# A change to a kernel

A Trainium2 kernel in Tile. Each change is traced through the code before it is run; then its result is given, and at the end why.

## The inputs

From the reference program:

~~~python
D_MODEL = 2048
BATCH = 1
SEQ = 256
DEPTH = 2
ATTN_HEADS = 8
QK_DIM = 64
V_DIM = 2 * QK_DIM
QK_WIDTH = ATTN_HEADS * 2 * QK_DIM
ATTN_WIDTH = ATTN_HEADS * V_DIM
Q_BLOCK = 128
ROPE_THETA = 10000.0
LRU_WIDTH = D_MODEL - ATTN_WIDTH
LRU_BLOCKS = 8
LRU_BLOCK = LRU_WIDTH // LRU_BLOCKS
LRU_CONV = 4
LRU_C = 8.0
D_FF = 3 * D_MODEL
FFN_CONV = 3
IN_WIDTH = 2 * QK_WIDTH + ATTN_WIDTH + 2 * LRU_WIDTH
EPS = 1e-6
kernel_name = "hymba_diffattn_rglru_convffn_trunk"
_drawn_inputs = setup_inputs
def setup_inputs(seed: int = 0) -> dict:
    key = jax.random.key(seed)
    ks = jax.random.split(key, 24)
    f32 = jnp.float32
    n = lambda k, shp, s: jax.random.normal(k, shp, f32) * s
    x = jax.random.normal(ks[0], (BATCH, SEQ, D_MODEL), f32)
    offs = jax.random.randint(ks[1], (BATCH, 1), 0, 1024, dtype=jnp.int32)
    positions = (offs + jnp.arange(SEQ, dtype=jnp.int32)[None, :]).astype(jnp.int32)
    u = jax.random.uniform(ks[2], (DEPTH, LRU_WIDTH), f32, minval=0.9, maxval=0.999)
    a0 = u ** (1.0 / LRU_C)
    lru_lambda = jnp.log(a0) - jnp.log1p(-a0)
    return {
        "x": x,
        "positions": positions,
        "attn_norm": 1.0 + n(ks[3], (DEPTH, D_MODEL), 0.02),
        "w_in": n(ks[4], (DEPTH, D_MODEL, IN_WIDTH), D_MODEL ** -0.5),
        "lambda_q1": n(ks[5], (DEPTH, QK_DIM), 0.1),
        "lambda_k1": n(ks[6], (DEPTH, QK_DIM), 0.1),
        "lambda_q2": n(ks[7], (DEPTH, QK_DIM), 0.1),
        "lambda_k2": n(ks[8], (DEPTH, QK_DIM), 0.1),
        "subln": 1.0 + n(ks[9], (DEPTH, V_DIM), 0.02),
        "lru_conv_w": n(ks[10], (DEPTH, LRU_CONV, LRU_WIDTH), LRU_CONV ** -0.5),
        "lru_conv_b": n(ks[11], (DEPTH, LRU_WIDTH), 0.01),
        "gate_a_w": n(ks[12], (DEPTH, LRU_BLOCKS, LRU_BLOCK, LRU_BLOCK), LRU_BLOCK ** -0.5),
        "gate_a_b": n(ks[13], (DEPTH, LRU_BLOCKS, LRU_BLOCK), 0.01),
        "gate_x_w": n(ks[14], (DEPTH, LRU_BLOCKS, LRU_BLOCK, LRU_BLOCK), LRU_BLOCK ** -0.5),
        "gate_x_b": n(ks[15], (DEPTH, LRU_BLOCKS, LRU_BLOCK), 0.01),
        "lru_lambda": lru_lambda,
        "lru_norm": 1.0 + n(ks[16], (DEPTH, LRU_WIDTH), 0.02),
        "w_out": n(ks[17], (DEPTH, D_MODEL, D_MODEL), D_MODEL ** -0.5),
        "mlp_norm": 1.0 + n(ks[18], (DEPTH, D_MODEL), 0.02),
        "w_up": n(ks[19], (DEPTH, D_MODEL, 2 * D_FF), D_MODEL ** -0.5),
        "ffn_conv_w": n(ks[20], (DEPTH, FFN_CONV, 2 * D_FF), FFN_CONV ** -0.5),
        "ffn_conv_b": n(ks[21], (DEPTH, 2 * D_FF), 0.01),
        "w_down": n(ks[22], (DEPTH, D_FF, D_MODEL), D_FF ** -0.5),
        "final_norm": 1.0 + n(ks[23], (D_MODEL,), 0.02),
    }
def setup_inputs(seed=0):
    import zlib
    import numpy as np
    out = dict(_drawn_inputs(seed))
    spreads = {}
    factors = {'subln': 4.165,
     'gate_a_b': 22.355,
     'gate_x_b': 8.0,
     'lru_norm': 3.698,
     'mlp_norm': 3.228,
     'ffn_conv_b': 5.909,
     'final_norm': 8.202}
    for name, (base, spread) in spreads.items():
        noise = np.random.default_rng([zlib.crc32(name.encode()), seed]).standard_normal(out[name].shape)
        drawn = base * np.exp(spread * noise) if base else spread * noise
        out[name] = __import__('jax').numpy.asarray(drawn.astype(out[name].dtype))
    for name, factor in factors.items():
        out[name] = (out[name] * factor).astype(out[name].dtype)
    return out
~~~

## The kernel

This version passes the check below. Parts that the changes do not touch are left out, as marked.

~~~python
import math
from contextlib import ExitStack
import concourse.bass as bass
import concourse.tile as tile
from concourse import mybir
from concourse._compat import with_exitstack
F32 = mybir.dt.float32
F32R = mybir.dt.float32r
I32 = mybir.dt.int32
AF = mybir.ActivationFunctionType
ALU = mybir.AluOpType
AX = mybir.AxisListType
P = 128
D_MODEL = 2048
SEQ = 256
DEPTH = 2
HEADS = 8
QK_DIM = 64
V_DIM = 128
LRU = 1024
LT = LRU // P
D_FF = 6144
EPS = 1e-6
KD = D_MODEL // P
NPAIR = KD // 2
NPH = D_FF // P // 2
UB = 16
U_IN = 40
U_OUT = 16
U_UP = 96
U_DN = 48
U_LAYER = U_IN + U_OUT + U_UP + U_DN
C_LCW, C_LCB, C_GB, C_LAM, C_LN, C_LRU = 0, 32, 40, 56, 64, 72
C_AN, C_MN, C_SUB, C_FCW, C_FCB, C_LAYER = 72, 88, 104, 105, 393, 489
C_FN = DEPTH * C_LAYER
C_ALL = C_FN + 16
K_ID, K_MASK, K_INVF, K_SIGN, K_ALL = 0, 128, 256, 257, 258
LAM_INIT = [0.8 - 0.6 * math.exp(-0.3 * l) for l in range(DEPTH)]
TWO_PI = 2.0 * math.pi
# ... lines 40 to 42 left out
MAGIC = 12582912.0
TURNS = 4096.0
SB = 8
RUN = 16
HI_SHARE = 0.65
FIRST = 4
FINE = 2
LEAD = 4
FULL = (0, 1)
HI_LEAD = 5
LO_LEAD = 4
RAW_BUFS = 3
HI_BUFS = 7
LO_BUFS = 6
@with_exitstack
def trunk_kernel(ctx: ExitStack, tc: tile.TileContext, w, x, gains, pos, cst, kc, lamv, gw, out):
    nc = tc.nc
    pe, act, dve, pool, sync = nc.tensor, nc.scalar, nc.vector, nc.gpsimd, nc.sync
    const = ctx.enter_context(tc.tile_pool(name="const", bufs=1))
    rawp = ctx.enter_context(tc.tile_pool(name="raw", bufs=RAW_BUFS))
    hip = ctx.enter_context(tc.tile_pool(name="hi", bufs=HI_BUFS))
    lop = ctx.enter_context(tc.tile_pool(name="lo", bufs=LO_BUFS))
    xhp = ctx.enter_context(tc.tile_pool(name="xh", bufs=KD))
    actp = ctx.enter_context(tc.tile_pool(name="actp", bufs=24))
    t2 = ctx.enter_context(tc.tile_pool(name="t2", bufs=8))
    t1 = ctx.enter_context(tc.tile_pool(name="t1", bufs=3))
    rp = ctx.enter_context(tc.tile_pool(name="rp", bufs=1))
    sm = ctx.enter_context(tc.tile_pool(name="sm", bufs=16))
    ps_main = ctx.enter_context(tc.tile_pool(name="ps_main", bufs=2, space=bass.MemoryType.PSUM))
    ps_sc = ctx.enter_context(tc.tile_pool(name="ps_sc", bufs=1, space=bass.MemoryType.PSUM))
    ps_t = ctx.enter_context(tc.tile_pool(name="ps_t", bufs=2, space=bass.MemoryType.PSUM))
    def tmp2(name):
        return t2.tile([P, 2, SEQ + 3], F32, tag="t2", name=name)[:, :, 0:SEQ]
    def tmp1(name, n=SEQ):
        return t1.tile([P, SEQ], F32, tag="t1", name=name)[:, 0:n]
    def small(name, n):
        return sm.tile([P, 16], F32, tag="sm", name=name)[:, 0:n]
    gain_sb = const.tile([P, 2 * KD], F32, name="gain_sb")
    cst_sb = const.tile([P, C_ALL], F32, name="cst_sb")
    kc_sb = const.tile([P, K_ALL], F32, name="kc_sb")
    lam_sb = t2.tile([P, 2, SEQ + 3], F32, tag="t2", name="lam_sb").rearrange("p a b -> p (a b)")[
        :, 0:DEPTH * 4 * QK_DIM
    ]
    pos_sb = t1.tile([P, SEQ], I32, tag="t1", name="pos_sb")
    x_sb = [const.tile([P, 2, SEQ], F32, name=f"x{i}") for i in range(NPAIR)]
    trig_sb = const.tile([P, 2, SEQ], F32, name="trig_sb")
    ones = const.tile([P, 1], F32, name="ones")
    mones = const.tile([P, 1], F32, name="mones")
    mhalf = const.tile([P, 2], F32, name="mhalf")
    half_sb = const.tile([P, 1], F32, name="half_sb")
    hb_sb = const.tile([P, DEPTH, 2 * LT], F32, name="hb_sb")
    sp2_sb = const.tile([P, DEPTH, LT], F32, name="sp2_sb")
    decay_sb = const.tile([P, DEPTH, LT], F32, name="decay_sb")
    gsub_sb = const.tile([P, DEPTH], F32, name="gsub_sb")
    nlam_sb = const.tile([P, DEPTH], F32, name="nlam_sb")
    ident = kc_sb[:, K_ID:K_ID + P]
    def ccol(l, c, n=1):
        at = l * C_LRU + c if c < C_LRU else (DEPTH - 1) * C_LRU + l * (C_LAYER - C_LRU) + c
        return cst_sb[:, at:at + n]
    raw_t, hi_t, lo_t = {}, {}, {}
    half_unit = UB * P // 2
    PROJECTED = [(0, i) for i in range(NPAIR) if i not in FULL]
# ... lines 105 to 109 left out
    for l in range(DEPTH):
        b = l * U_LAYER
        if l == 0:
# ... lines 113 to 116 left out
            order = [4, 5, 20, *range(6, 16), 21, 22, 23]
        else:
            order = [*range(0, 8)]
            for quarter in range(4):
                order += [16 + quarter, 8 + 2 * quarter, 9 + 2 * quarter]
            order += [20, 21, 22, 23]
        order += [*range(24, U_IN)]
        for half, i in PROJECTED:
            order += [U_IN + 8 * h + i for h in ((0, 1) if half is None else (half,))]
        order += [*range(U_IN + U_OUT, U_LAYER)]
        stream += [[(b + i, slice(0, UB * P))] for i in order]
    n_units = len(stream)
    state = {"load": 0, "hi": 0, "lo": 0, "blk": 0, "at": 0, "seq": 0, "side": 0}
    def new_raw(v):
        raw_t[v] = rawp.tile([P, UB * P], F32, tag="raw", name=f"raw{v}")
        return raw_t[v]
    def load_to(u):
        while state["load"] <= min(u, n_units - 1):
            v = state["load"]
            raw, at = new_raw(v), 0
            for unit, cols in stream[v]:
                n = cols.stop - cols.start
                sync.dma_start(out=raw[:, at:at + n], in_=w[unit, :, cols])
                at += n
            state["load"] += 1
    n_split = n_units * UB // SB
    def raw_part(v):
        ru, part = divmod(v, UB // SB)
        return raw_t[ru][:, part * SB * P:(part + 1) * SB * P]
    def hi_to(u):
        while state["hi"] <= min(u, n_split - 1):
            v = state["hi"]
            hi_t[v] = hip.tile([P, SB * P], F32R, tag="hi", name=f"hi{v}")
            act.activation(out=hi_t[v], in_=raw_part(v), func=AF.Copy)
            state["hi"] += 1
    def lo_to(u):
        while state["lo"] <= min(u, n_split - 1):
            v = state["lo"]
            lo_t[v] = lop.tile([P, SB * P], F32R, tag="lo", name=f"lo{v}")
            dve.tensor_tensor(out=lo_t[v], in0=raw_part(v), in1=hi_t[v].bitcast(F32), op=ALU.subtract)
            if (v + 1) % (UB // SB) == 0:
                raw_t.pop(v // (UB // SB))
            state["lo"] += 1
    deferred = []
    def defer(n, fn):
        state["seq"] += 1
        deferred.append((state["blk"] + n, state["seq"], fn))
    def steps(*pairs):
        for n, fn in pairs:
            defer(n, fn)
    def run_due(everything=False):
        while True:
            due = [d for d in deferred if everything or d[0] <= state["blk"]]
            if not due:
                return
            d = min(due, key=lambda e: e[0])
            deferred.remove(d)
            d[2]()
    def passed(blocks):
        state["blk"] += blocks
    def next_blocks(n, timed=True):
        b = state["at"]
        u, s = divmod(b, SB)
        if s == 0:
# ... lines 181 to 183 left out
            hi_to(u + HI_LEAD)
        elif s == SB // 2:
            lo_to(u + LO_LEAD)
            load_to(state["lo"] // (UB // SB) + RAW_BUFS - 1)
        state["at"] += n
        if timed:
            run_due()
            passed(n)
        return hi_t[u][:, s * P:(s + n) * P], lo_t[u][:, s * P:(s + n) * P]
    def narrow_group(dst, table, keys):
        last = len(keys) - 1
        for i, key in enumerate(keys):
            wh, wl = next_blocks(1)
            o = table[key]
            pe.matmul(out=dst, lhsT=wh, rhs=o[:, 0], start=(i == 0), stop=False)
            pe.matmul(out=dst, lhsT=wh, rhs=o[:, 1], start=False, stop=False)
            pe.matmul(out=dst, lhsT=wl, rhs=o[:, 0], start=False, stop=(i == last))
    def wide_items(bank, table, keys, first=True, last=True):
        end = len(keys) - 1
        return [(bank, table, key, first and i == 0, last and i == end) for i, key in enumerate(keys)]
    def runs(items):
        for i in range(0, len(items), RUN):
            run(items[i:i + RUN])
    def run(items):
        sides = (0, 1) if state["side"] == 0 else (1, 0)
        state["side"] = sides[1]
        taken = []
        for side in sides:
            for i, (dst, table, key, first, last) in enumerate(items):
                if side == sides[0]:
                    taken.append(next_blocks(1, timed=False))
                run_due()
                if side == 0:
                    o = table[key].rearrange("p a b -> p (a b)")
                else:
                    dst, o = dst[:, 0:SEQ], table[key][:, 0]
                pe.matmul(
                    out=dst, lhsT=taken[i][side], rhs=o, start=first and side == sides[0],
                    stop=last and side == sides[1], skip_group_check=True,
                )
                passed(HI_SHARE if side == 0 else 1.0 - HI_SHARE)
    def evacuate(pb, dst, wait=0):
        def second_halves():
            act.activation(out=dst, in_=pb[:, :, SEQ:], func=AF.Copy)
        def first_halves():
            dve.tensor_tensor(out=dst, in0=pb[:, :, 0:SEQ], in1=dst, op=ALU.add)
        steps((wait + 1, second_halves), (wait + 4, first_halves))
    def single(name):
        return banks(name)[:, 0]
    def banks(name):
        return ps_main.tile([P, 2, 512], F32, tag="main", name=name)
    def tbank(name, n=512):
        return ps_t.tile([P, 512], F32, tag="t", name=name)[:, 0:n]
    xh = {}
    def split_high(pool_, tag, name, src, scale):
        t = pool_.tile([P, 2, SEQ], F32R, tag=tag, name=name)
        act.activation(out=t[:, 0], in_=src, func=AF.Copy, scale=scale)
        return t
    def split_low(t, src, scale):
        dve.scalar_tensor_tensor(
            out=t[:, 1], in0=src, scalar=scale, in1=t[:, 0].bitcast(F32), op0=ALU.mult, op1=ALU.subtract
        )
    class Sums:
        def __init__(self, name, width):
            self.name, self.width, self.n = name, width, 0
        def add(self, sq):
            if self.n == 0:
                self.acc = rp.tile([P, 2, SEQ], F32, tag="acc", name=f"acc_{self.name}", bufs=1)
                self.kept = sq
            elif self.n == 1:
                dve.tensor_tensor(out=self.acc, in0=self.kept, in1=sq, op=ALU.add)
                self.kept = None
            else:
                dve.tensor_tensor(out=self.acc, in0=self.acc, in1=sq, op=ALU.add)
            self.n += 1
        def fold(self):
            dve.tensor_tensor(out=self.acc[:, 0], in0=self.acc[:, 0], in1=self.acc[:, 1], op=ALU.add)
        def total(self):
            ps = tbank(f"ss_{self.name}", 2)
            for tb in range(2):
                pe.matmul(
                    out=ps[:, tb:tb + 1], lhsT=self.acc[:, 0, tb * P:(tb + 1) * P], rhs=ones, start=True, stop=True
                )
            self.column([ps[:, 0:1], ps[:, 1:2]])
        def column(self, sums):
            v = small(f"v_{self.name}", 2)
            for tb in range(2):
                dve.tensor_scalar(
                    out=v[:, tb:tb + 1], in0=sums[tb], scalar1=1.0 / self.width, scalar2=EPS, op0=ALU.mult, op1=ALU.add
                )
            self.col = rp.tile([P, 2], F32, tag=f"col_{self.name[0]}", name=f"col_{self.name}", bufs=2)
            pool.tensor_tensor(out=self.col, in0=v, in1=mhalf, op=ALU.pow)
        def spread(self):
            pb = tbank(f"rb_{self.name}", SEQ)
            for tb in range(2):
                pe.matmul(
                    out=pb[:, tb * P:(tb + 1) * P], lhsT=self.col[:, tb:tb + 1].to_broadcast([P, P]), rhs=ident,
                    start=True, stop=True,
                )
            return pb
        def to_row(self):
            pb = self.spread()
            self.row = rp.tile([P, SEQ], F32, tag=f"row_{self.name[0]}", name=f"row_{self.name}", bufs=1)
            act.activation(out=self.row, in_=pb, func=AF.Copy)
        def finish(self, start):
            steps((start, self.fold), (start + 8, self.total), (start + 17, self.to_row))
        def row2(self):
            return self.row.unsqueeze(1).to_broadcast([P, 2, SEQ])
    def setup_tables():
        n, f = tmp2("turns"), tmp2("rest")
        ang, many = tmp1("ang"), tmp1("many")
        def twice(t):
            return t.unsqueeze(1).to_broadcast([P, 2, SEQ])
        def angle():
            dve.tensor_copy(out=many, in_=pos_sb)
            dve.tensor_scalar(out=ang, in0=many, scalar1=kc_sb[:, K_INVF:K_INVF + 1], scalar2=None, op0=ALU.mult)
        def coarse():
            pool.tensor_scalar(
                out=many, in0=ang, scalar1=1.0 / (TWO_PI * TURNS), scalar2=MAGIC, op0=ALU.mult, op1=ALU.add
            )
            pool.tensor_scalar(out=many, in0=many, scalar1=1.0, scalar2=-MAGIC, op0=ALU.mult, op1=ALU.add)
        def less_coarse():
            for c in (C1, C2):
                dve.scalar_tensor_tensor(
                    out=ang, in0=many, scalar=-c * TURNS, in1=ang, op0=ALU.mult, op1=ALU.add
                )
        def turns():
            for i, quarter in enumerate((0.25, 0.0)):
                pool.tensor_scalar(
                    out=n[:, i], in0=ang, scalar1=1.0 / TWO_PI, scalar2=quarter, op0=ALU.mult, op1=ALU.add
                )
            for c in (MAGIC, -MAGIC):
                pool.tensor_scalar(out=n, in0=n, scalar1=1.0, scalar2=c, op0=ALU.mult, op1=ALU.add)
        def reduced():
            dve.scalar_tensor_tensor(out=f, in0=n, scalar=-C1, in1=twice(ang), op0=ALU.mult, op1=ALU.add)
            for count, c in ((n, C2), (n, C3), (twice(many), C3 * TURNS)):
                dve.scalar_tensor_tensor(out=f, in0=count, scalar=-c, in1=f, op0=ALU.mult, op1=ALU.add)
            pool.tensor_scalar(
                out=f[:, 0], in0=f[:, 0], scalar1=1.0, scalar2=0.25 * TWO_PI, op0=ALU.mult, op1=ALU.add
            )
        def mirrored(side):
            pool.tensor_scalar(out=n, in0=f, scalar1=-1.0, scalar2=side * math.pi, op0=ALU.mult, op1=ALU.add)
        def folded(side):
            dve.tensor_tensor(out=f, in0=f, in1=n, op=ALU.min if side > 0 else ALU.max)
        def sines():
            act.activation(out=trig_sb, in_=f, func=AF.Sin)
        def signed():
            dve.tensor_scalar(
                out=trig_sb[:, 1], in0=trig_sb[:, 1], scalar1=kc_sb[:, K_SIGN:K_SIGN + 1], scalar2=None, op0=ALU.mult
            )
        steps(
            (0, angle), (8, coarse), (24, less_coarse), (30, turns), (50, reduced), (64, lambda: mirrored(1)),
            (76, lambda: folded(1)), (84, lambda: mirrored(-1)), (96, lambda: folded(-1)), (104, sines), (120, signed),
        )
    def setup_decay():
        def both(c, n):
            return cst_sb[:, 0:DEPTH * C_LRU].rearrange("p (l c) -> p l c", l=DEPTH)[:, :, c:c + n]
        def vec(name):
            return small(name, DEPTH * LT).rearrange("p (l c) -> p l c", l=DEPTH)
        lam = both(C_LAM, LT)
        e, z, z2, q = (vec(name) for name in ("e", "z", "z2", "q"))
        def exps():
            act.activation(out=e, in_=lam, func=AF.Abs)
            act.activation(out=e, in_=e, func=AF.Exp, scale=-1.0)
        def argument():
            dve.tensor_scalar(out=z, in0=e, scalar1=2.0, scalar2=None, op0=ALU.add)
            dve.reciprocal(out=z, in_=z)
            dve.tensor_mul(out=z, in0=z, in1=e)
            dve.tensor_mul(out=z2, in0=z, in1=z)
            dve.tensor_scalar(out=q, in0=z2, scalar1=1.0 / 19.0, scalar2=None, op0=ALU.mult)
        def terms(a, b):
            for i in range(a, b, -1):
                dve.scalar_tensor_tensor(
                    out=q, in0=q, scalar=1.0 / (2 * i + 1), in1=z2, op0=ALU.add, op1=ALU.mult
                )
        def close():
            dve.scalar_tensor_tensor(out=q, in0=q, scalar=1.0, in1=z, op0=ALU.add, op1=ALU.mult)
            dve.tensor_scalar(out=e, in0=lam, scalar1=-2.0, scalar2=0.0, op0=ALU.mult, op1=ALU.max)
            dve.scalar_tensor_tensor(out=sp2_sb, in0=q, scalar=4.0, in1=e, op0=ALU.mult, op1=ALU.add)
            dve.tensor_scalar(out=decay_sb, in0=sp2_sb, scalar1=-2.0, scalar2=None, op0=ALU.mult)
            dve.tensor_scalar(out=hb_sb, in0=both(C_GB, 2 * LT), scalar1=0.5, scalar2=None, op0=ALU.mult)
        steps((0, exps), (6, argument), (12, lambda: terms(8, 4)), (16, lambda: terms(4, 0)), (20, close))
    def setup_lambda():
        s = small("s", 2 * DEPTH)
        pairs = lam_sb.rearrange("p (m t b) -> p m t b", t=2, b=QK_DIM)
        def dots():
            pr = tmp2("pr")[:, 0].rearrange("p (m b) -> p m b", b=QK_DIM)
            dve.tensor_tensor(out=pr, in0=pairs[:, :, 0], in1=pairs[:, :, 1], op=ALU.mult)
            dve.reduce_sum(out=s, in_=pr, axis=AX.X)
        def exps():
            act.activation(out=s, in_=s, func=AF.Exp)
# ... lines 375 to 381 left out
                dve.tensor_scalar(
                    out=gsub_sb[:, l:l + 1], in0=ccol(l, C_SUB), scalar1=1.0 - LAM_INIT[l], scalar2=None,
                    op0=ALU.mult,
                )
        steps((0, dots), (8, exps), (16, close))
    mixed = {}
    pair = {}
    def lru_front(l, j):
        i = j % 2
        if i == 0:
            pair.clear()
            for name in ("gl", "th", "bx"):
                pair[name] = actp.tile([P, 2, SEQ], F32, tag="a", name=f"{name}{l}_{j}")
            pair["xc"] = tmp2(f"xc{l}_{j}")
        both = dict(pair)
        xc, gl = both["xc"][:, i], both["gl"][:, i]
        xg = t2.tile([P, 2, SEQ + 3], F32, tag="t2", name=f"xg{l}_{j}")
        xs, body = xg[:, 0], xg[:, :, 3:]
        cw = ccol(l, C_LCW + 4 * j, 4)
        pool.memset(xs[:, 0:3], 0.0)
        def scaled():
            dve.tensor_tensor(out=body, in0=body, in1=norms["n"].row2(), op=ALU.mult)
        def first_tap():
            act.activation(out=xc, in_=xs[:, 0:SEQ], func=AF.Identity, scale=cw[:, 0:1], bias=ccol(l, C_LCB + j))
            act.activation(out=gl, in_=body[:, 1], func=AF.Gelu_apprx_tanh)
        def taps():
            for t in range(1, 4):
                dve.scalar_tensor_tensor(
                    out=xc, in0=xs[:, t:t + SEQ], scalar=cw[:, t:t + 1], in1=xc, op0=ALU.mult, op1=ALU.add
                )
        def start(n=0):
            steps((n + 6, scaled), (n + 9, first_tap), (n + 13, taps))
            if i:
                lru_back(l, j - 1, both, n + 25)
        return body, start
    def lru_back(l, j0, both, n):
        gl, th, bx, xc = (both[name] for name in ("gl", "th", "bx", "xc"))
        y = bx
        tl = {}
        def gates():
            tl["gp"] = [tbank(f"gp{l}_{j0 + i}") for i in range(2)]
            for i in range(2):
                for g in range(2):
                    pe.matmul(
                        out=tl["gp"][i][:, g * SEQ:(g + 1) * SEQ], lhsT=gate_w[g * LT + j0 + i], rhs=xc[:, i],
                        start=True, stop=True,
                    )
            if j0 == LT - 2:
                gate_w.clear()
        def tanhs(i):
            j, gp, tr = j0 + i, tl["gp"][i], th[:, i]
            if i == 0:
                tl["ti"], tl["u"] = tmp2(f"ti{l}_{j0}"), tmp2(f"u{l}_{j0}")
            sp, rate = sp2_sb[:, l, j:j + 1], decay_sb[:, l, j:j + 1]
            act.activation(out=tr, in_=gp[:, 0:SEQ], func=AF.Tanh, scale=0.5, bias=hb_sb[:, l, j:j + 1])
            act.activation(
                out=tl["ti"][:, i], in_=gp[:, SEQ:], func=AF.Tanh, scale=0.5, bias=hb_sb[:, l, LT + j:LT + j + 1]
            )
            act.activation(out=tl["u"][:, i], in_=tr, func=AF.Exp, scale=rate, bias=rate)
            act.activation(out=tr, in_=tr, func=AF.Tanh, scale=sp, bias=sp)
        def guess():
            act.activation(out=tl["u"], in_=tl["u"], func=AF.Identity, scale=0.5, bias=half_sb)
        def gated():
            dve.scalar_tensor_tensor(out=bx, in0=tl["ti"], scalar=1.0, in1=xc, op0=ALU.add, op1=ALU.mult)
        def invert():
            t, u = tl["ti"], tl["u"]
            dve.scalar_tensor_tensor(out=t, in0=th, scalar=1.0, in1=u, op0=ALU.add, op1=ALU.mult)
            dve.scalar_tensor_tensor(out=u, in0=t, scalar=2.0, in1=u, op0=ALU.subtract, op1=ALU.mult)
        def root():
            tl["sq"] = tmp2(f"sq{l}_{j0}")
            act.activation(out=tl["sq"], in_=th, func=AF.Sqrt)
        def decay():
            act.activation(out=th, in_=tl["u"], func=AF.Identity, scale=-2.0, bias=mones)
        def force():
            sq = tl["sq"]
            dve.scalar_tensor_tensor(out=sq, in0=sq, scalar=-1.0, in1=tl["u"], op0=ALU.mult, op1=ALU.mult)
            dve.tensor_tensor(out=bx, in0=sq, in1=bx, op=ALU.mult)
        def scans():
            for i in range(2):
                dve.tensor_tensor_scan(
                    out=tl["sq"][:, i], data0=th[:, i], data1=bx[:, i], initial=0.0, op0=ALU.mult, op1=ALU.add
                )
        def gate():
            dve.tensor_tensor(out=y, in0=tl["sq"], in1=gl, op=ALU.mult)
            lru_y[j0] = y
        def square():
            act.activation(out=gl, in_=y, func=AF.Square)
        def summed():
            lru_sums[l].add(gl)
            if j0 == LT - 2:
                lru_sums[l].finish(12)
                for p in range(0, LT, 2):
                    lru_split(l, p, 36 + 20 * p)
        steps(
            (n, gates), (n + 4, lambda: tanhs(0)), (n + 8, lambda: tanhs(1)), (n + 11, guess), (n + 12, root),
            (n + 19, gated), (n + 20, invert), (n + 24, decay), (n + 26, force), (n + 31, scans), (n + 34, gate),
            (n + 40, square), (n + 46, summed),
# ... lines 479 to 482 left out
        def scaled():
            y = lru_y[j0]
            dve.tensor_tensor(out=y, in0=y, in1=lru_sums[l].row2(), op=ALU.mult)
        def high():
            for i in range(2):
                parts[i] = split_high(actp, "a", f"ml{l}_{j0 + i}", lru_y[j0][:, i], ccol(l, C_LN + j0 + i))
        def low():
            y = lru_y.pop(j0)
            for i in range(2):
                split_low(parts[i], y[:, i], ccol(l, C_LN + j0 + i))
                mixed[HEADS + j0 + i] = parts[i]
        steps((start, scaled), (start + 3, high), (start + 7, low))
    lru_sums = {}
    SEG = ((0, P), (P, 3 * P))
    vals = {}
    def attention(l, h, tabs):
# ... lines 499 to 507 left out
        def turns():
            dve.stream_shuffle(rot, qk, [(i + 16) % 32 for i in range(32)])
            dve.tensor_tensor(out=qk, in0=qk, in1=cr, op=ALU.mult)
        def rope():
            dve.tensor_tensor(out=rot, in0=rot, in1=sr, op=ALU.mult)
            dve.tensor_tensor(out=qk, in0=qk, in1=rot, op=ALU.add)
        def scores():
            s = tl["s"] = ps_sc.tile([P, 2, 512], F32, tag="sc", name=f"s{l}_{h}")
            for qb, (a, b) in enumerate(SEG):
                for c in range(2):
                    r = slice(c * QK_DIM, (c + 1) * QK_DIM)
                    pe.matmul(
                        out=s[:, c, a:b], lhsT=qk[r, 0, quarters[qb]], rhs=qk[r, 1, 0:(qb + 1) * P],
                        start=True, stop=True,
                    )
        def maxima():
            s = tl["s"]
            diag = s.rearrange("p c (b t) -> p c b t", b=2)[:, :, :, 0:P]
            mask = kc_sb[:, K_MASK:K_MASK + P].unsqueeze(1).unsqueeze(1).to_broadcast([P, 2, 2, P])
            dve.tensor_tensor(out=diag, in0=diag, in1=mask, op=ALU.add)
            for qb, (a, b) in enumerate(SEG):
                dve.reduce_max(out=mx[:, qb], in_=s[:, :, a:b], axis=AX.X)
            dve.tensor_scalar(out=mx, in0=mx, scalar1=-scale, scalar2=None, op0=ALU.mult)
        scale = QK_DIM ** -0.5
        def exps():
            s = tl["s"]
            tl["p"] = [
                actp.tile([P, 4 * P], F32, tag="a", name=f"pr{l}_{h}_{c}")[:, 0:3 * P] for c in range(2)
# ... lines 536 to 542 left out
        def weights():
            dve.reciprocal(out=tot, in_=tot)
            dve.tensor_scalar(
                out=tot[:, :, 1], in0=tot[:, :, 1], scalar1=nlam_sb[:, l:l + 1], scalar2=None, op0=ALU.mult
            )
        def second():
            p1 = tl["p"][1]
            for qb, (a, b) in enumerate(SEG):
                act.activation(out=p1[:, a:b], in_=p1[:, a:b], func=AF.Copy, scale=tot[:, qb, 1:2])
        def difference():
            p0, p1 = tl["p"]
            for qb, (a, b) in enumerate(SEG):
                dve.scalar_tensor_tensor(
                    out=p0[:, a:b], in0=p0[:, a:b], scalar=tot[:, qb, 0:1], in1=p1[:, a:b],
                    op0=ALU.mult, op1=ALU.add,
                )
        def turn():
            tb = tl["tb"] = tbank(f"at{l}_{h}", 3 * P)
            for i in range(3):
                pe.transpose(out=tb[:, i * P:(i + 1) * P], in_=tl["p"][0][:, i * P:(i + 1) * P], identity=ident)
            tl.pop("p")
        def turned():
            tl["at"] = t2.tile([P, 4 * P + 6], F32, tag="t2", name=f"at_sb{l}_{h}")[:, 0:3 * P]
            act.activation(out=tl["at"], in_=tl["tb"], func=AF.Copy)
        def values():
            at, ob = tl["at"], tbank(f"ob{l}_{h}", 2 * P)
            g, c = divmod(h, 4)
            v = [vals[g, tb][:, c * P:(c + 1) * P] for tb in range(2)]
            pe.matmul(out=ob[:, 0:P], lhsT=at[:, 0:P], rhs=v[0], start=True, stop=True)
            pe.matmul(out=ob[:, P:], lhsT=at[:, P:2 * P], rhs=v[0], start=True, stop=False)
            pe.matmul(out=ob[:, P:], lhsT=at[:, 2 * P:], rhs=v[1], start=False, stop=True)
            tl["ob"] = ob
        def squares():
            o = tl["o"] = tmp1(f"o{l}_{h}")
            for qb, r in enumerate(quarters):
                act.activation(out=o[:, r], in_=tl["ob"][:, r], func=AF.Square, accum_out=ss[:, qb:qb + 1])
        def mean():
            dve.tensor_scalar(out=ss, in0=ss, scalar1=1.0 / V_DIM, scalar2=EPS, op0=ALU.mult, op1=ALU.add)
            pool.tensor_tensor(out=rs, in0=ss, in1=mhalf, op=ALU.pow)
        def normed():
            for qb, r in enumerate(quarters):
                act.activation(out=tl["o"][:, r], in_=tl["ob"][:, r], func=AF.Copy, scale=rs[:, qb:qb + 1])
        def back():
            tb = tl["tb"] = tbank(f"ot{l}_{h}", SEQ)
            for qb, r in enumerate(quarters):
                pe.transpose(out=tb[:, r], in_=tl["o"][:, r], identity=ident)
        def high():
            tl["m"] = split_high(actp, "a", f"ma{l}_{h}", tl["tb"], gsub_sb[:, l:l + 1])
        def low():
            split_low(tl["m"], tl["tb"], gsub_sb[:, l:l + 1])
            mixed[h] = tl["m"]
        def start():
            if h == HEADS - 1:
                a, b, c = 19, 51, 83
            else:
                a, b, c = 22, 54, 98
            steps(
                (5, turns), (8, rope), (a, scores), (a + 3, maxima), (a + 10, exps), (a + 16, weights),
                (a + 19, second), (a + 22, difference), (b, turn), (b + 3, turned), (b + 12, values), (b + 15, squares),
                (b + 19, mean), (b + 24, normed), (c, back), (c + 3, high), (c + 7, low),
            )
        return qk, start
    hidden = {}
    def mlp_front(l, i):
        us = t2.tile([P, 2, SEQ + 3], F32, tag="t2", name=f"us{l}_{i}")
        pool.memset(us[:, :, 1:3], 0.0)
        body = us[:, :, 3:]
        def scaled(s=None, source=None):
            dst, row = (body, norms["m"].row2()) if s is None else (body[:, s], norms["m"].row)
            dve.tensor_tensor(out=dst, in0=dst if source is None else source, in1=row, op=ALU.mult)
        cc = tmp2(f"cc{l}_{i}")
        tiles = (i, 2 * NPH + i)
        t = actp.tile([P, 2, SEQ], F32R, tag="a", name=f"h{l}_{i}")
        def first_tap(s):
            act.activation(
                out=cc[:, s], in_=us[:, s, 1:SEQ + 1], func=AF.Identity, scale=ccol(l, C_FCW + 3 * tiles[s]),
                bias=ccol(l, C_FCB + tiles[s]),
            )
        def taps(s):
            for j in range(1, 3):
                dve.scalar_tensor_tensor(
                    out=cc[:, s], in0=us[:, s, j + 1:j + 1 + SEQ], scalar=ccol(l, C_FCW + 3 * tiles[s] + j),
                    in1=cc[:, s], op0=ALU.mult, op1=ALU.add,
                )
        def gelu():
            act.activation(out=cc[:, 0], in_=cc[:, 0], func=AF.Gelu_apprx_tanh)
        def close():
            dve.tensor_tensor(out=cc[:, 0], in0=cc[:, 0], in1=cc[:, 1], op=ALU.mult)
        def high():
            act.activation(out=t[:, 0], in_=cc[:, 0], func=AF.Copy)
        def low():
            dve.tensor_tensor(out=t[:, 1], in0=cc[:, 0], in1=t[:, 0].bitcast(F32), op=ALU.subtract)
            hidden[i] = t
        def start():
            steps(
                (5, scaled), (8, lambda: first_tap(0)), (8, lambda: first_tap(1)), (11, lambda: taps(0)),
                (12, lambda: taps(1)), (14, gelu), (18, close), (20, high), (23, low),
            )
        def by_halves(pair):
            one = pair(0)
            runs(wide_items(one, xh, features))
            steps(
                (1, lambda: act.activation(out=body[:, 0], in_=one[:, SEQ:], func=AF.Copy)),
                (3, lambda: dve.tensor_tensor(out=body[:, 0], in0=one[:, 0:SEQ], in1=body[:, 0], op=ALU.add)),
                (5, lambda: scaled(0)), (7, lambda: first_tap(0)), (9, lambda: taps(0)), (11, gelu),
            )
            two = pair(1)[:, 0:SEQ]
            narrow_group(two, xh, features)
            steps(
                (0, lambda: scaled(1, two)), (1, lambda: first_tap(1)), (3, lambda: taps(1)), (6, close),
                (8, high), (10, low),
            )
        return body, start, by_halves
    def next_operand(k, gain, tag):
        xk = x_sb[k // 2][:, k % 2]
        xh[k] = split_high(xhp, "xh", f"xh{tag}_{k}", xk, gain)
        split_low(xh[k], xk, gain)
    def square_pair(i, sums):
        sq = tmp2(f"xq_{sums.name}_{i}")
        act.activation(out=sq, in_=x_sb[i], func=AF.Square)
        sums.add(sq)
    norms = {}
    features = range(KD)
    def wide_pair(name, made):
        pb = banks(name)
        runs([item for s in range(2) for item in wide_items(pb[:, s], xh, features)])
        evacuate(pb, made[0])
        made[1]()
    def value_step(pv, k, wh, wl):
        for tb in range(2):
            run_due()
            th_, tl_ = (xh[k][:, s, tb * P:(tb + 1) * P] for s in range(2))
            pe.matmul(out=pv[:, tb], lhsT=th_, rhs=wh, start=(k == 0), stop=False)
            pe.matmul(out=pv[:, tb], lhsT=th_, rhs=wl, start=False, stop=False)
            pe.matmul(out=pv[:, tb], lhsT=tl_, rhs=wh, start=False, stop=(k == KD - 1))
            passed(2)
    def value_banks(l, g):
        return ps_sc.tile([P, 2, 512], F32, tag="sc", name=f"pv{l}_{g}")
    def value_quarter(l, g, quarter, pv):
        for k in range(4 * quarter, 4 * quarter + 4):
            wh, wl = next_blocks(4, timed=False)
            value_step(pv, k, wh, wl)
        if quarter == 3:
            defer(4, lambda: values_out(l, g, pv))
    def values_out(l, g, pv):
        for tb in range(2):
            v = actp.tile([P, 512], F32, tag="a", name=f"v{l}_{g}_{tb}")
            act.activation(out=v, in_=pv[:, tb], func=AF.Copy, scale=norms["n"].col[:, tb:tb + 1])
            vals[g, tb] = v
    def first_stage():
        fronts = [lru_front(0, j) for j in range(2)]
        rb = [banks(f"rb0_{j}") for j in range(2)]
        pv = value_banks(0, 0)
        n = norms["n"]
        tiles = KD * 8 // SB
        state["hi"] = state["lo"] = 4 * FINE // 2
        def part(table, u, g, k):
            at = (k % 2) * 4 * P
            return table[2 * u + g][:, at:at + 4 * P]
        def prepare(k):
            u = k // 2
            next_operand(k, gain_sb[:, k:k + 1], "s")
            if u >= FINE:
                if k % 2:
                    hi_to(2 * u + 1)
                    lo_to(2 * u + 1)
                return
            for g in range(2):
                v = 2 * u + g
                if k % 2 == 0:
                    hi_t[v] = hip.tile([P, SB * P], F32R, tag="hi", name=f"hi{v}")
                    lo_t[v] = lop.tile([P, SB * P], F32R, tag="lo", name=f"lo{v}")
                at = (k % 2) * 4 * P
                raw = raw_part(v)[:, at:at + 4 * P]
                act.activation(out=part(hi_t, u, g, k), in_=raw, func=AF.Copy)
                dve.tensor_tensor(
                    out=part(lo_t, u, g, k), in0=raw, in1=part(hi_t, u, g, k).bitcast(F32), op=ALU.subtract
                )
        def recurrent(k, side):
            u = k // 2
            for s in range(4):
                run_due()
                dst = rb[s // 2][:, s % 2]
                if side == 0:
                    pe.matmul(
                        out=dst, lhsT=part(hi_t, u, 0, k)[:, s * P:(s + 1) * P], rhs=xh[k].rearrange("p a b -> p (a b)"),
                        start=(k == 0), stop=(k == KD - 1), skip_group_check=True,
                    )
                else:
                    pe.matmul(
                        out=dst[:, 0:SEQ], lhsT=part(lo_t, u, 0, k)[:, s * P:(s + 1) * P], rhs=xh[k][:, 0],
                        start=False, stop=False, skip_group_check=True,
                    )
                passed(HI_SHARE if side == 0 else 1.0 - HI_SHARE)
        def values(k):
            value_step(pv, k, part(hi_t, k // 2, 1, k), part(lo_t, k // 2, 1, k))
        for k in range(0, KD + LEAD, 2):
            if k < KD:
                prepare(k)
                prepare(k + 1)
                raw_t.pop(k // 2, None)
                square_pair(k // 2, n)
                load_to(k // 2 + RAW_BUFS)
                if k == KD - 2:
                    n.finish(24)
            if k >= LEAD:
                i = k - LEAD
                if i == 0:
                    for kk in (0, 1):
                        for side in range(2):
                            recurrent(kk, side)
                        values(kk)
                else:
                    for kk, side in ((i, 0), (i, 1), (i + 1, 1), (i + 1, 0)):
                        recurrent(kk, side)
                if i == KD - 2:
                    for j, (body, start) in enumerate(fronts):
                        evacuate(rb[j], body, 4 * j)
                        start(6 + 6 * j)
                if i:
                    for kk in (i, i + 1):
                        values(kk)
                for g in range(2):
                    hi_t.pop(i + g)
                    lo_t.pop(i + g)
                if i >= KD - 6:
                    hi_to(tiles + (i - KD + 6) + 1)
                    lo_to(tiles + (i - KD + 6))
        state["at"] = tiles * SB
        defer(4, lambda: values_out(0, 0, pv))
    gate_w = {}
    def load_gates(l):
        for i in range(4):
            t = actp.tile([P, 4, P], F32, tag="a", name=f"gw{l}_{i}")
            sync.dma_start(out=t, in_=gw[l][:, 4 * i:4 * i + 4])
            for b in range(4):
                gate_w[4 * i + b] = t[:, b]
    def later_inputs():
        load_gates(0)
        sync.dma_start(out=kc_sb[:, P:], in_=kc[:, P:])
        sync.dma_start(out=pos_sb, in_=pos[0].partition_broadcast(P))
        sync.dma_start(out=cst_sb[:, DEPTH * C_LRU:], in_=cst[:, DEPTH * C_LRU:])
        sync.dma_start(out=lam_sb, in_=lamv[0].partition_broadcast(P))
    def add_group(pb, k):
        xk = x_sb[k // 2][:, k % 2]
        for s in range(2):
            dve.tensor_tensor(out=xk, in0=pb[:, s * SEQ:(s + 1) * SEQ], in1=xk, op=ALU.add)
    def add_pair(pb, i):
        for s in range(2):
            dve.tensor_tensor(out=x_sb[i], in0=pb[:, :, s * SEQ:(s + 1) * SEQ], in1=x_sb[i], op=ALU.add)
    def final_gain(k):
        xk = x_sb[k // 2][:, k % 2]
        act.activation(out=xk, in_=xk, func=AF.Copy, scale=cst_sb[:, C_FN + k:C_FN + k + 1])
    def closing_norm(pb):
        n = norms["n"]
        ss = [tbank(f"ss_last_{tb}", 1) for tb in range(2)]
        sq = tmp2("sq_last")
        def add_square(s):
            act.activation(out=sq[:, s], in_=x_sb[-1][:, s], func=AF.Square)
        def add_sums(src, start=False, stop=False):
            for tb in range(2):
                pe.matmul(out=ss[tb], lhsT=src[:, tb * P:(tb + 1) * P], rhs=ones, start=start, stop=stop)
        add_square(0)
        final_gain(KD - 2)
        steps(
            (2, n.fold), (12, lambda: add_sums(n.acc[:, 0], start=True)), (14, lambda: add_sums(sq[:, 0])),
        )
        narrow_group(pb[:, 0:SEQ], hidden, range(NPH, 2 * NPH))
        dve.tensor_tensor(out=x_sb[-1][:, 1], in0=pb[:, 0:SEQ], in1=x_sb[-1][:, 1], op=ALU.add)
        add_square(1)
        add_sums(sq[:, 1], stop=True)
        final_gain(KD - 1)
        n.column(ss)
        rows = n.spread().unsqueeze(1).to_broadcast([P, 2, SEQ])
        for i in range(NPAIR):
            dve.tensor_tensor(out=x_sb[i], in0=x_sb[i], in1=rows, op=ALU.mult)
            (sync if i % 2 else nc.scalar).dma_start(out=out[:, 2 * i:2 * i + 2], in_=x_sb[i])
    def wake_clock():
        zeros = actp.tile([P, 2, SEQ], F32, tag="a", name="zeros")
        dve.memset(zeros, 0.0)
        woken = tbank("woken")
        for _ in range(2):
            pe.matmul(out=woken, lhsT=zeros[:, 0, 0:P], rhs=zeros, start=True, stop=True)
        seen = small("seen", 1)
        defer(8, lambda: dve.tensor_copy(out=seen, in_=woken[:, 0:1]))
    with tc.manual_schedule():
        nc.scalar.dma_start(out=gain_sb, in_=gains)
        for k in range(2 * FINE):
            u, part = divmod(k, 2)
            raw = new_raw(u) if part == 0 else raw_t[u]
            if k and part == 0:
                sync.dma_start(out=x_sb[u], in_=x[:, k:k + 2])
# ... lines 835 to 859 left out
        for l in range(DEPTH):
            last = l == DEPTH - 1
            lru_sums[l] = Sums(f"l{l}", LRU)
            norm = norms["n"]
            if l:
                load_gates(l)
            else:
                defer(24, later_inputs)
                defer(60, setup_decay)
                defer(100, setup_lambda)
                defer(150, setup_tables)
                first_stage()
            for j in range(0 if l else 2, LT):
                wide_pair(f"rb{l}_{j}", lru_front(l, j))
                if l and 3 <= j < LT - 1:
                    if j == 3:
                        pv = value_banks(l, 0)
                    value_quarter(l, 0, j - 3, pv)
                if l == 0 and j == 2:
                    pv = value_banks(l, 1)
                    value_quarter(l, 1, 0, pv)
            if l:
                pv = value_banks(l, 1)
            for quarter in range(1 - l, 4):
                value_quarter(l, 1, quarter, pv)
            tabs = rp.tile([P, 2, SEQ], F32, tag="tabs", name=f"tabs{l}", bufs=1)
            dve.tensor_tensor(out=tabs, in0=trig_sb, in1=norm.row2(), op=ALU.mult)
            for h in range(HEADS):
                wide_pair(f"qk{l}_{h}", attention(l, h, tabs))
            mn = norms["m"] = Sums(f"m{l}", D_MODEL)
            for n, (half, i) in enumerate(PROJECTED):
                if n == len(PROJECTED) - 1:
                    for s in range(2):
                        k, pb = 2 * i + s, single(f"po{l}_{half}_{i}_{s}")
                        runs(wide_items(pb, mixed, range(HEADS)))
                        add_group(pb, k)
                        next_operand(k, ccol(l, C_MN + k), f"m{l}")
                    square_pair(i, mn)
                    break
                pb = banks(f"po{l}_{half}_{i}")
                items = [[], []]
                for s in range(2):
                    if half != 1:
                        items[s] += [wide_items(pb[:, s], mixed, range(HEADS, HEADS + LT), last=half is not None)]
                    if half != 0:
                        items[s] += [wide_items(pb[:, s], mixed, range(HEADS), first=half is not None)]
                runs([item for parts in zip(*items) for part in parts for item in part])
                add_pair(pb, i)
                if half != 0:
                    for k in (2 * i, 2 * i + 1):
                        next_operand(k, ccol(l, C_MN + k), f"m{l}")
                    square_pair(i, mn)
            mixed.clear()
            mn.finish(13)
            for half in range(2):
                for i in range(half * NPH, (half + 1) * NPH):
                    made = mlp_front(l, i)
                    if i % NPH == NPH - 1:
                        made[2](lambda s: banks(f"pu{l}_{i}_{s}")[:, 0])
                    else:
                        wide_pair(f"pu{l}_{i}", made)
                if half:
                    norms["n"] = Sums("n_last" if last else f"n{l}", D_MODEL)
                keys = range(half * NPH, (half + 1) * NPH)
                def arrived(k):
                    if half and not last:
                        next_operand(k, ccol(l + 1, C_AN + k), f"n{l}")
                for i in range(NPAIR):
                    if i < NPAIR - 1:
                        pb = banks(f"pd{l}_{half}_{i}")
                        runs([item for s in range(2) for item in wide_items(pb[:, s], hidden, keys)])
                        add_pair(pb, i)
                        for k in (2 * i, 2 * i + 1):
                            arrived(k)
                    elif last and half:
                        pb = single(f"pd{l}_{half}_{i}_0")
                        runs(wide_items(pb, hidden, keys))
                        add_group(pb, 2 * i)
                        break
                    else:
                        pb = [single(f"pd{l}_{half}_{i}_{s}") for s in range(2)]
                        both = [item for b in pb for item in wide_items(b, hidden, keys)]
                        runs(both[:2 * RUN])
                        defer(2, lambda k=2 * i, pb=pb: add_group(pb[0], k))
                        defer(4, lambda k=2 * i: arrived(k))
                        runs(both[2 * RUN:])
                        add_group(pb[1], 2 * i + 1)
                        arrived(2 * i + 1)
                    if half:
                        square_pair(i, norms["n"])
                        if last:
                            for k in (2 * i, 2 * i + 1):
                                final_gain(k)
                if not (last and half):
                    hidden.clear()
            if not last:
                norms["n"].finish(13)
        closing_norm(single("pd_closing"))
def _feature_order():
    rows = []
    for c in range(2):
        for quad in range(2):
            for half in range(2):
                rows += [c * QK_DIM + half * 32 + quad * 16 + i for i in range(16)]
    return rows
def _weight_stream(np, w_in, w_out, w_up, w_down):
    units = np.empty((DEPTH * U_LAYER, P, UB, P), np.float32)
    order = np.array(_feature_order())
    for l in range(DEPTH):
        b = l * U_LAYER
        wi = w_in[l].reshape(KD, P, U_IN, P)
        for j in range(LT):
            xg = np.stack([wi[:, :, 24 + j], wi[:, :, 32 + j]])
            units[b + 2 * j:b + 2 * j + 2] = xg.reshape(2, UB, P, P).transpose(0, 2, 1, 3)
        if l == 0:
            first = units[0:FIRST].reshape(FIRST, P, KD, P).transpose(2, 0, 1, 3)
            units[0:FIRST] = first.reshape(FIRST, UB, P, P).transpose(0, 2, 1, 3)
        wv = w_in[l][:, 2048:3072].reshape(4, 4, P, 2, 4, P).transpose(3, 0, 2, 1, 4, 5)
        units[b + 16:b + 24] = wv.reshape(8, P, UB, P)
        for h in range(HEADS):
            units[b + 24 + 2 * h] = wi[:, :, h][:, :, order].transpose(1, 0, 2)
            units[b + 25 + 2 * h] = wi[:, :, HEADS + h][:, :, order].transpose(1, 0, 2)
        b += U_IN
        for half, rows in enumerate((slice(1024, 2048), slice(0, 1024))):
            wo = w_out[l][rows].reshape(8, P, 8, 2, P).transpose(2, 1, 3, 0, 4)
            units[b + 8 * half:b + 8 * half + 8] = wo.reshape(8, P, UB, P)
        b += U_OUT
        wu = w_up[l].reshape(KD, P, 2, 2 * NPH, P)
        wd = w_down[l].reshape(2, NPH, P, KD, P)
        for half in range(2):
            part = wu[:, :, :, half * NPH:(half + 1) * NPH].transpose(3, 2, 1, 0, 4)
            units[b:b + 2 * NPH] = part.reshape(2 * NPH, P, UB, P)
            b += 2 * NPH
            dn = wd[half].transpose(2, 0, 1, 3).reshape(24, UB, P, P).transpose(0, 2, 1, 3)
            units[b:b + 24] = dn
            b += 24
    return units.reshape(DEPTH * U_LAYER, P, UB * P)
def _columns(np, a):
    a = np.asarray(a)
    return np.ascontiguousarray(a.reshape(-1, P).T)
def kernel(
    x, positions, attn_norm, w_in, lambda_q1, lambda_k1, lambda_q2, lambda_k2, subln, lru_conv_w, lru_conv_b,
    gate_a_w, gate_a_b, gate_x_w, gate_x_b, lru_lambda, lru_norm, w_out, mlp_norm, w_up, ffn_conv_w, ffn_conv_b,
    w_down, final_norm,
):
    import numpy as np
    import concourse.bacc as bacc
    from concourse.bass_utils import run_bass_kernel_spmd
    f = lambda a: np.asarray(a)
    packed = []
    for l in range(DEPTH):
# ... lines 1011 to 1049 left out
    args = [
        nc.dram_tensor(n, a.shape, mybir.dt.from_np(a.dtype), kind="ExternalInput").ap() for n, a in arrays.items()
    ]
    args.append(nc.dram_tensor("out_0", (P, KD, SEQ), F32, kind="ExternalOutput").ap())
# ... lines 1054 to 1056 left out
    got = np.asarray(r.results[0]["out_0"])
    return np.ascontiguousarray(got.transpose(1, 0, 2).reshape(D_MODEL, SEQ).T)[None]
~~~

## The check

Each version is built for the chip and then run in the instruction-level simulator with its race detector on. The run must end, and the outputs must be finite and agree with the reference within bounds. A version can fail by a data race, a semaphore race, a deadlock, NaN or inf, wrong values, a read of memory that it has not written, or a refusal by the build. The simulator fills memory that was never written with NaN and refuses most reads of bytes that still belong to an earlier tile. Tile gives a tile its slot at its first write; tiles of one tag take their slots in the order in which the code first writes them, while other ready work may be reordered; a deadlock over slots is found when the kernel is built.

## Change 1, to the kernel above

~~~diff
--- before.py
+++ after.py
@@ -228,8 +228,6 @@
         def first_halves():
             dve.tensor_tensor(out=dst, in0=pb[:, :, 0:SEQ], in1=dst, op=ALU.add)
         steps((wait + 1, second_halves), (wait + 4, first_halves))
-    def single(name):
-        return banks(name)[:, 0]
     def banks(name):
         return ps_main.tile([P, 2, 512], F32, tag="main", name=name)
     def tbank(name, n=512):
@@ -412,7 +410,7 @@
         def start(n=0):
             steps((n + 6, scaled), (n + 9, first_tap), (n + 13, taps))
             if i:
-                lru_back(l, j - 1, both, n + 25)
+                lru_back(l, j - 1, both, n + (25 if l else 30))
         return body, start
     def lru_back(l, j0, both, n):
         gl, th, bx, xc = (both[name] for name in ("gl", "th", "bx", "xc"))
@@ -594,6 +592,8 @@
         def start():
             if h == HEADS - 1:
                 a, b, c = 19, 51, 83
+            elif h == 0:
+                a, b, c = 22, 63, 98
             else:
                 a, b, c = 22, 54, 98
             steps(
@@ -744,7 +744,7 @@
                 square_pair(k // 2, n)
                 load_to(k // 2 + RAW_BUFS)
                 if k == KD - 2:
-                    n.finish(24)
+                    n.finish(32)
             if k >= LEAD:
                 i = k - LEAD
                 if i == 0:
@@ -758,7 +758,7 @@
                 if i == KD - 2:
                     for j, (body, start) in enumerate(fronts):
                         evacuate(rb[j], body, 4 * j)
-                        start(6 + 6 * j)
+                        start(10 + 6 * j)
                 if i:
                     for kk in (i, i + 1):
                         values(kk)
@@ -890,7 +890,7 @@
             for n, (half, i) in enumerate(PROJECTED):
                 if n == len(PROJECTED) - 1:
                     for s in range(2):
-                        k, pb = 2 * i + s, single(f"po{l}_{half}_{i}_{s}")
+                        k, pb = 2 * i + s, tbank(f"po{l}_{half}_{i}_{s}")
                         runs(wide_items(pb, mixed, range(HEADS)))
                         add_group(pb, k)
                         next_operand(k, ccol(l, C_MN + k), f"m{l}")
@@ -915,7 +915,7 @@
                 for i in range(half * NPH, (half + 1) * NPH):
                     made = mlp_front(l, i)
                     if i % NPH == NPH - 1:
-                        made[2](lambda s: banks(f"pu{l}_{i}_{s}")[:, 0])
+                        made[2](lambda s: tbank(f"pu{l}_{i}_{s}"))
                     else:
                         wide_pair(f"pu{l}_{i}", made)
                 if half:
@@ -932,12 +932,12 @@
                         for k in (2 * i, 2 * i + 1):
                             arrived(k)
                     elif last and half:
-                        pb = single(f"pd{l}_{half}_{i}_0")
+                        pb = banks(f"pd{l}_{half}_{i}_0")[:, 0]
                         runs(wide_items(pb, hidden, keys))
                         add_group(pb, 2 * i)
                         break
                     else:
-                        pb = [single(f"pd{l}_{half}_{i}_{s}") for s in range(2)]
+                        pb = [tbank(f"pd{l}_{half}_{i}_{s}") for s in range(2)]
                         both = [item for b in pb for item in wide_items(b, hidden, keys)]
                         runs(both[:2 * RUN])
                         defer(2, lambda k=2 * i, pb=pb: add_group(pb[0], k))
@@ -954,7 +954,7 @@
                     hidden.clear()
             if not last:
                 norms["n"].finish(13)
-        closing_norm(single("pd_closing"))
+        closing_norm(banks("pd_closing")[:, 0])
 def _feature_order():
     rows = []
     for c in range(2):
~~~

### Trace

1. The diff, in order:
 - `single` is deleted; it took bank 0 of a two-bank `main` tile (`ps_main`, 2 slots).
 - `lru_front`: `lru_back` starts at n+30 instead of n+25 for layer 0. This moves `gp` (tag `t`) and `ti`, `u`, `sq` (tag `t2`).
 - `attention`: head 0 gets b=63 instead of 54. This moves its `t` tiles of `turn` and `values`, and `at_sb`, `o`, `ss` and `rs`.
 - `n.finish(24)` becomes 32: fold, total, to_row.
 - `start(6 + 6 * j)` becomes `10 + 6 * j`.
 - The last `po` pair, the last `pu` of each half and the last `pd` pair move to `tbank` (`ps_t`, tag `t`, 2 slots of one bank).
 - The last `pd` of the last layer and `pd_closing` spell out `banks(...)[:, 0]`.

2. Is a use of `single` left? The printed calls were po, pd (two) and closing, and all four are rewritten. Left-out lines cannot be checked. `banks(...)[:, 0]` is what `single` returned, so those two places keep their bytes.

3. Are the new operands legal? `tbank` defaults to n=512 and returns [P, 512] fp32, 2048 bytes, one whole bank. `run` writes `dst` 512 wide for the high side and `dst[:, 0:SEQ]` for the low side. When the low side goes first, `start` covers 256 columns and the later high matmul finds clear bits in 256..511. The Trainium skill's PSUM page says that `first_mm` clears the whole bank's bits on the quadrants written and that a matmul without it overwrites where the bit is clear. Each `tbank` tile is alone in its bank, so no other group loses bits. PSUM still totals 4+2+2=8 banks.

4. Can the two `t` slots deadlock at the new users?
 - po: s=0 writes a tile, `add_group` reads it at once, and s=1 takes the other. The attention tail must be over: head 7 starts near block 640 and its `low` falls at 640+90=730. The six half-0 pairs of 16 items alone pass 640..736, before the rest. No `t` tile of it is live here.
 - pu: `one` is read by steps at 1 and 3, while `two` runs its 16-key `narrow_group`; `two` is read by the step at 0 in the next run. Except in the last layer's second half, the next `t` users are the pd pair, after seven 48-item pairs. `ss_m` (21) and `rb_m` (30) precede all pu steps that read the row.
 - pd: `both` has 48 items. Runs of 16 and 16 finish bank 0 (24 items) and do 8 of bank 1; `add_group(pb[0])` comes 2 blocks into the remaining 16, and `add_group(pb[1])` after. Two tiles, no third between them. `norms["n"].finish(13)` comes later, with total at 21.
 - closing: `ss_last_0/1` take both slots at step 12; `spread` takes a third after `n.column(ss)` has read both. This closes in program order.

5. Does `row` exist when `scaled` asks for it? Each `first_stage` trip with i ≥ 0 passes 8 recurrent and 8 value blocks. Trips i=0..8 pass 80 blocks, so finish at k=14 is set at 80: fold 112, total 120, to_row 129. At i=14, after 80+32+8=120 blocks, the fronts start: j=0 `scaled` at 120+16=136, j=1 at 142. `values_out(0, 0, pv)` falls at 128+4=132 and needs `col`, made at 120. All orders hold.

6. Do `t` tiles fit there? The slots are free.

7. Does tag `t2` (8 slots) overflow with the later `lru_back`? Layer 0 blocks: j=2 runs 128..160, values 160..176, j=3 176..208, j=4 208..240, j=5 240..272, j=6 272..304, j=7 304..336. The table steps start at about 150: n lives 180..246, f 200..254.
 - Pair 0: ti and u from 170, sq from 178, xc to 185, ti to 186, u to 192, sq to 200. At 180 live: xc0, ti, u, sq, xc2 (from 169), xg3 (from 176), n. Seven.
 - Pair 2: gates at 208+30=238, ti and u 242, sq 250. At 242 live: xc2, n, f, xg4, xg5, ti, u. Seven. n's last reader is `folded(-1)` at 246; xc4 arrives at 249, again seven; sq at 250 makes eight: xc2, f, xg4, xg5, ti, u, xc4, sq. Exactly 8 slots.
 Could n slip past 250? Due steps fire at the next `run_due`, before each block of at most 0.65 here, and in due order, so 246.7 at worst. The next first write is xg6's memset at 272; xg4, f, xc2, ti and u end at 253, 254, 257, 258 and 264. Eight is full and not exceeded.
 - Pair 4: gates 302; at 314 live xc4, xg6, xg7, ti, u, xc6, sq. Seven.
 - Pair 6: gates 366, the `gate` step at 400; head 0's first evacuation is at 417. The allocation lines of `qk` and `rot` are left out.

8. Are the LRU results still ready for their consumers? The last `summed` is at 366+46=412, total 432, to_row 441, splits 448, 488, 528 and 568, `low` at 575. The projections that read `mixed[HEADS + ...]` start at 640. `gate_w.clear()` runs at 366, long before `load_gates(1)`.

9. Head 0 with b=63, start 416: turn 479, turned 482, values 491, normed 503, back 514, low 521. Head 1, start 448: turn 502, turned 505, values 514, normed 526, back 546. Slots of `t`: at 502, ob0 and at1, two. At 514, ob0 and at1 are finished, and ot0 and ob1 take both. Head 2's turn at 534 finds ot0 gone. The LRU's `ss` and `rb` at 432 and 441 precede 479. Never three.

10. Other tags: `p0` of head 0 lives to 479 rather than 470. Near then `actp` holds 4 value tiles, at most 4 y tiles, 2 split parts and 2 p tiles, well below 24. `o0` lives 494..514 and `o1` from 517, inside three `t1` slots. `difference` at 416+44=460 still precedes `turn`. `ss` and `rs` move together, at 494 and 498.

11. Forecast: the riskiest accesses are the layer-0 `sq` at block 250, which fills the eighth `t2` slot and is closed by `folded(-1)` at 246, and the pd pair on both `t` slots, closed by the two `add_group` reads ahead of the next `tbank`. Nothing printed leaves a reader behind a needed slot, a missing row or a shared bank. A pass is expected; the residue is in the left-out lines and the exactly full `t2`.

Verdict before the run: it passes the check (chance of passing: 88 in 100).

### Result

The version passed the check. It also gave the right result on a Trainium2 chip.

## Why change 1 passed

A near version deadlocked:

~~~text
DeadlockException: Deadlock detected!
Tile ss_last_1_20712 (needed by I-20754, InstMatmult from kernel.py::804) is waiting for a slot of tag 't' of pool 'ps_t' (bufs=2); all of that tag's slots are held by pd_closing_20710, ss_last_0_20711.
If the tiles on a line above must be live at the same time, raise bufs= for their tag or give some of them another tag.
  line 1054, in kernel: with tile.TileContext(nc) as tc:
~~~

From that version to this one:

~~~diff
--- before.py
+++ after.py
@@ -933,5 +933,5 @@
                             arrived(k)
                     elif last and half:
-                        pb = tbank(f"pd{l}_{half}_{i}_0")
+                        pb = banks(f"pd{l}_{half}_{i}_0")[:, 0]
                         runs(wide_items(pb, hidden, keys))
                         add_group(pb, 2 * i)
@@ -955,5 +955,5 @@
             if not last:
                 norms["n"].finish(13)
-        closing_norm(tbank("pd_closing"))
+        closing_norm(banks("pd_closing")[:, 0])
 def _feature_order():
     rows = []
~~~

The easiest place to break is the end of the last layer. `closing_norm` makes two `ps_t` tiles, `ss = [tbank(f"ss_last_{tb}", 1) for tb in range(2)]`. They are first written by the deferred `add_sums(n.acc[:, 0], start=True)` at step 12, inside the 24-key `narrow_group`, and read only by `n.column(ss)`. The tile `pb` is live across that time: `narrow_group` writes it from its first key and `dve.tensor_tensor` reads it only after the last. Three accumulators are therefore live together.

Here `closing_norm(banks("pd_closing")[:, 0])` puts `pb` in tag `main`, so the two `ss_last` tiles exactly fill the two slots of `t`. `n.spread()` asks for a third only after `n.column(ss)` has read both.

The near version passed `tbank("pd_closing")`. Its message says `ss_last_1` waits while `pd_closing` and `ss_last_0` hold both slots. Neither can be freed: their last writes and reads come, in code order, after the matmul that waits, and `tc.manual_schedule()` makes each engine issue in that order. The other differing line, `pd{l}_{half}_{i}_0`, is not named in the message; `add_group(pb, 2 * i)` reads that tile before `closing_norm` starts. The rule, two slots for `t`, comes from the code and the message.

The trace in hindsight. The forecast was right. Step 4 decided it: "`ss_last_0/1` take both slots at step 12", which recounts as two tiles in two slots, with `spread` after `n.column(ss)`. It did not say that `pd_closing` must stay outside `t`; step 2 notes only that `banks(...)[:, 0]` keeps its bytes, and step 11 ranks the eighth `t2` slot and the pd pair as riskiest instead.

The recounts hold: finish set at block 80, `sq` at 250 as the eighth `t2` tile, head 0's `turn` at 479, and 24 plus 8 items in the first 32 of the pd pair. Steps 2, 4 and 7 leaned on left-out lines (other `single` uses, `PROJECTED`, `qk` and `rot`); the pass on simulator and chip settles those doubts for this version.

To carry over. When accumulators are moved to a pool tag with fewer or smaller slots, count at each use every tile of that tag live from its first write to its last read, including tiles first written by deferred steps that fire inside a long matmul group.
